# A change to a kernel

A Trainium2 kernel in raw Bass. Each change is traced through the code before it is run; then its result is given, and at the end why.

## The inputs

From the reference program:

~~~python
D_MODEL = 1024
BATCH = 1
SEQ = 2048
DEPTH = 1
MEM_LEN = 256
GLA_HEADS = 4
GLA_DK = D_MODEL // 16
GLA_DV = D_MODEL // 8
GLA_KW = GLA_HEADS * GLA_DK
GLA_WIDTH = GLA_HEADS * GLA_DV
GLA_GATE_RANK = 16
GLA_TAU = 16.0
GLA_CHUNK = 64
CONV_CH = D_MODEL // 4
CONV_WIDTH = 3
XA_HEADS = 4
XA_DH = D_MODEL // 16
XA_WIDTH = XA_HEADS * XA_DH
MIX_WIDTH = GLA_WIDTH + CONV_CH + XA_WIDTH
IN_SIZES = (GLA_KW, GLA_KW, GLA_WIDTH, GLA_WIDTH, GLA_GATE_RANK,
            CONV_CH, CONV_CH, CONV_CH, XA_WIDTH)
IN_COLS = sum(IN_SIZES)
D_FF = 4 * D_MODEL
LN_EPS = 1e-5
RMS_EPS = 1e-6
kernel_name = "hybrid_gla_shortconv_memxattn_deepnorm"
_drawn_inputs = setup_inputs
def setup_inputs(seed: int = 0) -> dict:
    key = jax.random.key(seed)
    ks = jax.random.split(key, 20)
    f32 = jnp.float32
    beta = (8.0 * DEPTH) ** -0.25
    def nrm(k, shape, scale):
        return jax.random.normal(k, shape, f32) * scale
    L = DEPTH
    return {
        "x": jax.random.normal(ks[0], (BATCH, SEQ, D_MODEL), f32),
        "mem": jax.random.normal(ks[1], (BATCH, MEM_LEN, D_MODEL), f32),
        "w_in": nrm(ks[2], (L, D_MODEL, IN_COLS), D_MODEL ** -0.5),
        "w_gate_up": nrm(ks[3], (L, GLA_GATE_RANK, GLA_KW), GLA_GATE_RANK ** -0.5),
        "b_gate": nrm(ks[4], (L, GLA_KW), 0.1),
        "conv_w": nrm(ks[5], (L, CONV_WIDTH, CONV_CH), CONV_WIDTH ** -0.5),
        "gla_norm_g": 1.0 + nrm(ks[6], (L, GLA_DV), 0.02),
        "w_mem_kv": nrm(ks[7], (L, D_MODEL, 2 * XA_WIDTH), D_MODEL ** -0.5),
        "w_out": nrm(ks[8], (L, MIX_WIDTH, D_MODEL), beta * MIX_WIDTH ** -0.5),
        "ln1_g": 1.0 + nrm(ks[9], (L, D_MODEL), 0.02),
        "ln1_b": nrm(ks[10], (L, D_MODEL), 0.02),
        "w_ff1": nrm(ks[11], (L, D_MODEL, D_FF), D_MODEL ** -0.5),
        "w_ff2": nrm(ks[12], (L, D_FF, D_MODEL), beta * D_FF ** -0.5),
        "ln2_g": 1.0 + nrm(ks[13], (L, D_MODEL), 0.02),
        "ln2_b": nrm(ks[14], (L, D_MODEL), 0.02),
    }
def setup_inputs(seed=0):
    import zlib
    import numpy as np
    out = dict(_drawn_inputs(seed))
    spreads = {}
    factors = {'b_gate': 6.1,
     'gla_norm_g': 22.899,
     'ln1_g': 2.734,
     'ln1_b': 2.766,
     'ln2_g': 7.522,
     'ln2_b': 7.883,
     'mem': 3.957,
     'w_mem_kv': 3.886}
    for name, (base, spread) in spreads.items():
        noise = np.random.default_rng([zlib.crc32(name.encode()), seed]).standard_normal(out[name].shape)
        drawn = base * np.exp(spread * noise) if base else spread * noise
        out[name] = __import__('jax').numpy.asarray(drawn.astype(out[name].dtype))
    for name, factor in factors.items():
        out[name] = (out[name] * factor).astype(out[name].dtype)
    return out
~~~

## The kernel

This version passes the check below. Parts that the changes do not touch are left out, as marked.

~~~python
from contextlib import ExitStack
import concourse.bass as bass
from concourse import mybir
F32 = mybir.dt.float32
F32R = mybir.dt.float32r
U8 = mybir.dt.uint8
ALU = mybir.AluOpType
ACT = mybir.ActivationFunctionType
AX_X = mybir.AxisListType.X
P = 128
BLK = 512
CH = 128
NCH = BLK // CH
LEVELS = [1, 2, 4, 8, 16, 32, 64]
DK, DV, HEADS = 64, 128, 4
# ... lines 16 to 25 left out
OB_XA, OB_GLA, OB_USES = 0, 4, 12
AUX_LOW, AUX_GATE, AUX_GLA, AUX_PAIR, AUX_USES = 0, 1, 3, 7, 17
# ... lines 28 to 42 left out
def hybrid_layer(nc, x, mem, w_in, w_gate_up, b_gate, conv_w, gla_norm_g, w_mem_kv, w_out,
                 ln1_g, ln1_b, w_ff1, w_ff2, ln2_g, ln2_b, normed, out):
    S, D = x.shape[1], x.shape[2]
# ... lines 46 to 73 left out
    with ExitStack() as ctx:
        def sb(name, shape, dt=F32):
            return ctx.enter_context(nc.sbuf_tensor(name, shape, dt))
        def sem(name):
            return ctx.enter_context(nc.semaphore(name))
# ... lines 79 to 99 left out
        with ExitStack() as expand:
            def expand_sb(name, shape, dt=F32):
                return expand.enter_context(nc.sbuf_tensor(name, shape, dt))
# ... lines 103 to 115 left out
            with ExitStack() as early:
                early.enter_context(nc.sbuf_tensor("x_hi_first", [P, 3, 7, 512], F32R))
                x_ops2 = early.enter_context(nc.sbuf_tensor("x_ops2", [P, 2048], F32))
                early.enter_context(nc.sbuf_tensor("x_hi_rest", [P, 1536], F32))
                early.enter_context(nc.sbuf_tensor("x_lo_first", [P, 3, 7, 512], F32R))
                early.enter_context(nc.sbuf_tensor("x_lo_part", [P, 1560], F32))
# ... lines 122 to 125 left out
        with ExitStack() as contract:
            def contract_sb(name, shape, dt=F32):
                return contract.enter_context(nc.sbuf_tensor(name, shape, dt))
# ... lines 129 to 144 left out
        v_rows = sb("v_rows", [P, NCH, HEADS * DV])
# ... lines 146 to 154 left out
        q_dec = sb("q_dec", [P, BLK])
        state = sb("state", [P, 2, 2, DV])
        oT = sb("oT", [P, 2, BLK])
# ... lines 158 to 167 left out
        k_dec_rows = xp[:, 0:2, :].rearrange("p a (b n) -> p (a b) n", n=P)
        probs = xpT[:, 0, 0:2 * CH]
        mkT = sb("mkT", [P, 2, M], F32R)
        mv = sb("mv", [P, 2, 256])
        mem_rows = [v_rows[:, 2 * m:2 * m + 2, :].rearrange("p a n -> p (a n)") for m in range(2)]
# ... lines 173 to 188 left out
        ob = ctx.enter_context(nc.psum_tensor("ob", [P, 512], F32))
        aux = ctx.enter_context(nc.psum_tensor("aux", [P, 512], F32))
# ... lines 191 to 196 left out
        ob_done, ob_free = sem("ob_done"), sem("ob_free")
        aux_done, aux_free = sem("aux_done"), sem("aux_free")
# ... lines 199 to 216 left out
        ff.banks, ff.main_banks, ff.sc_banks = [sc[0], sc[1], ob, aux], main_banks, sc_banks
        ff.main, ff.xg_banks = main, [[sc[0], sc[1]], [ob, aux]]
# ... lines 219 to 233 left out
        def mixer_blocks_over(eng):
# ... lines 235 to 238 left out
            eng.wait_ge(aux_done, AUX_USES * NBLK)
# ... lines 240 to 387 left out
        def _(pe):
# ... lines 389 to 394 left out
                        ins = pe.transpose(sc[b][:, P * k:P * k + P], src, ident[:, :])
                    ins.then_inc(sc_done[b], 1)
            def column_quarter(t, j, q):
                if q == 0:
                    pe.wait_ge(lo_done, slot_n(t, j) + 1)
                    pe.wait_ge(main_free[j % 4], turn(t, j))
                hi = w_hi[:, j % RING, :].rearrange("p (k n) -> p k n", k=KT)
                lo = w_lo[:, j % RING, :].rearrange("p (k n) -> p k n", k=KT)
                for k in (2 * q, 2 * q + 1):
                    ins = three(main[j % 4][:, :], hi[:, k, :], lo[:, k, :], xT_hi[:, k, :], xT_lo[:, k, :],
                                k == 0, k == KT - 1)
                if q == 3:
                    ins.then_inc(main_done, 1)
            def column_tile(t, j):
                for q in range(4):
                    column_quarter(t, j, q)
            def row_piece(t, j0, i, c, a_hi, a_lo, kt0):
                j = j0 + i
                if c == 0:
                    pe.wait_ge(lo_done, slot_n(t, j) + 1)
                if i == 0:
                    pe.wait_ge(main_free[c], turn(t, j0))
                hi = w_hi[:, j % RING, :].rearrange("p (k n) -> p k n", k=2)
                lo = w_lo[:, j % RING, :].rearrange("p (k n) -> p k n", k=2)
                tok = slice(P * c, P * c + P)
                for k in range(2):
                    ins = three(main[c][:, :], a_hi[:, kt0 + k, tok], a_lo[:, kt0 + k, tok], hi[:, k, :],
                                lo[:, k, :], i == 0 and k == 0, i == 3 and k == 1)
                if i == 3:
                    ins.then_inc(main_done, 1)
                elif c == 3:
                    ins.then_inc(row_used, 1)
            def output_piece(t, j0, i, c):
                if j0 == J_OUT_A and c == 0:
                    pe.wait_ge(y_ready, 8 * (t - 1) + K_READY[i])
                row_piece(t, j0, i, c, y_hi, y_lo, 2 * K_ORDER[i])
            def aux_turn(t, use):
                pe.wait_ge(aux_free, AUX_USES * t + use)
            def transpose_k(t, hp):
                pe.wait_ge(prep_ready, 2 * t + hp + 1)
                aux_turn(t, AUX_GLA + AUX_PAIR * hp)
                for c in range(NCH):
                    ins = pe.transpose(aux[:, P * c:P * c + P], k_dec[:, CH * c:CH * c + CH], ident[:, :])
                ins.then_inc(aux_done, 1)
            def score(t, hp, c):
                tok = slice(CH * c, CH * c + CH)
                if c == 0:
                    pe.wait_ge(prep_ready, 2 * t + hp + 1)
                for e in range(2):
                    pe.wait_ge(sc_free[e], SC_USES * t + SC_FIRST + SC_GLA + 4 * hp + c)
                for l in range(7):
                    if l == 0:
                        k_side = kT[:, hp, tok]
                    elif l < 6:
                        k_side = k_lev[:, l - 1, tok]
                    else:
                        k_side = k_top[:, c, :]
                    for part in range(2 if l < 6 else 1):
                        keys = slice(64 * part, 64 * part + 64)
                        for e in range(2):
                            head = slice(64 * e, 64 * e + 64)
                            ins = pe.matmul(sc[e][keys, 64 * l:64 * l + 64], k_side[head, keys],
                                            q_lev[head, l, 64 * c:64 * c + 64], start=True, stop=True)
                for part in range(2):
                    keys = slice(64 * part, 64 * part + 64)
                    for e in range(2):
                        head = slice(64 * e, 64 * e + 64)
                        ins = pe.matmul(sc[e][keys, 448:449], gate[head, hp, CH * c + 64 * part:CH * c + 64 * part + 64],
                                        ones[head, 0:1], start=True, stop=True)
                        if part == 1:
                            ins.then_inc(sc_done[e], 1)
            def attend(t, hp, c):
                tok = slice(CH * c, CH * c + CH)
                for e in range(2):
                    pe.wait_ge(sc_free[e], SC_USES * t + SC_FIRST + SC_GLA + 4 * hp + c + 1)
                pe.wait_ge(ob_free, OB_USES * t + OB_GLA + 4 * hp + c)
# ... lines 471 to 481 stand in the diff
                                    v_rows[:, c, DV * (2 * hp + e):DV * (2 * hp + e) + DV], start=True, stop=True)
                ins.then_inc(aux_done, 1)
            def mean_square(t, hp, e):
                aux_turn(t, AUX_GLA + AUX_PAIR * hp + 5 + e)
                pe.wait_ge(sq_ready, 4 * t + 2 * hp + e + 1)
                pe.matmul(aux[:, :], ones[:, :], rr[:, e, :], start=True, stop=True).then_inc(aux_done, 1)
            def xattn_score(t, j):
                if j == 0:
                    for i in range(2):
                        pe.wait_ge(main_free[i], turn(t, J_XQ) + 1)
                for e in range(2):
                    pe.wait_ge(sc_free[e], SC_USES * t + SC_FIRST + SC_XA + 2 * j)
                for i in range(2):
                    for n, (q_part, k_part) in enumerate(((xq_low, mkT), (xqT, mk_low), (xqT, mkT))):
                        for e in range(2):
                            ins = pe.matmul(sc[e][:, M * i:M * i + M], q_part[64 * e:64 * e + 64, i, P * j:P * j + P],
                                            k_part[64 * e:64 * e + 64, i, :], start=n == 0, stop=n == 2)
                            if i == 1 and n == 2:
                                ins.then_inc(sc_done[e], 1)
            def xattn_transpose(t, j):
                pe.wait_ge(xp_ready, 4 * t + j + 1)
                for m in range(2):
                    pe.wait_ge(sc_free[m], SC_USES * t + SC_FIRST + SC_XA + 2 * j + 1)
                    for h in range(4):
                        ins = pe.transpose(sc[m][:, P * h:P * h + P], xp[:, h, P * m:P * m + P], ident[:, :])
                    ins.then_inc(sc_done[m], 1)
            def xattn_attend(t, j):
                pe.wait_ge(sc_free[0], SC_USES * t + SC_FIRST + SC_XA + 2 * j + 2)
                pe.wait_ge(sc_free[1], SC_USES * t + SC_FIRST + SC_XA + 2 * j + 2)
                pe.wait_ge(ob_free, OB_USES * t + OB_XA + j)
                for i in range(2):
                    for m in range(2):
                        for e in range(2):
                            ins = pe.matmul(ob[64 * e:64 * e + 64, P * i:P * i + P],
                                            mv[:, m, P * i + 64 * e:P * i + 64 * e + 64],
                                            xpT[:, m, P * (2 * i + e):P * (2 * i + e) + P],
                                            start=(m == 0), stop=(m == 1))
                ins.then_inc(ob_done, 1)
            def mixer_block(t, with_out):
                def x_transposes(j):
                    pe.wait_ge(x_landed[j], 16 * t)
                    transposes(SC_USES * t + SC_FIRST + SC_XT + j, j)
                if with_out:
                    for piece in range(16):
                        if piece in X_BEFORE:
                            x_transposes(X_BEFORE.index(piece))
                        output_piece(t, J_OUT_A, piece // 4, piece % 4)
                pe.wait_ge(sc_free[0], SC_USES * t + SC_FIRST + 4)
                pe.wait_ge(sc_free[1], SC_USES * t + SC_FIRST + 4)
                aux_turn(t, AUX_LOW)
                for k in range(KT):
                    pe.matmul(aux[0:6 * RANK, :], low[:, k, :], xT_lo[:, k, :], start=k == 0, stop=False)
                    ins = pe.matmul(aux[0:6 * RANK, :], low[:, k, :], xT_hi[:, k, :], start=False, stop=k == KT - 1)
                ins.then_inc(aux_done, 1)
                for i in range(2):
                    column_tile(t, J_XQ + i)
                    aux_turn(t, AUX_GATE + i)
                    pe.matmul(aux[:, :], w_gate[:, P * i:P * i + P], lowT, start=True, stop=True
                              ).then_inc(aux_done, 1)
                column_tile(t, J_Q)
                q_fill = [lambda q=q: column_quarter(t, J_Q + 1, q) for q in range(4)]
                out_fill = [lambda i=i, c=c: output_piece(t, J_OUT_B, i, c) for i in range(4) for c in range(4)]
                k_fill = [lambda q=q: column_quarter(t, J_K, q) for q in range(4)]
                if with_out:
                    fill = q_fill + out_fill + k_fill
                    parts = [(fill[6 * j:6 * j + 4], fill[6 * j + 4:6 * j + 6]) for j in range(4)]
                else:
                    fill = q_fill + k_fill + [lambda j=j, q=q: column_quarter(t, j, q)
                                              for j in (J_K + 1, J_C0, J_H0) for q in range(4)]
                    parts = [(fill[5 * j:5 * j + 4], fill[5 * j + 4:5 * j + 5]) for j in range(4)]
                for j in range(4):
                    xattn_score(t, j)
                    for piece in parts[j][0]:
                        piece()
                    xattn_transpose(t, j)
                    for piece in parts[j][1]:
                        piece()
                    xattn_attend(t, j)
                for j in (J_K + 1, J_C0, J_H0) if with_out else ():
                    column_tile(t, j)
                for i in range(4):
# ... lines 563 to 612 left out
            def values(i, m):
                pe.wait_ge(lo_done, 3 + i)
                for k in range(4):
                    tok = slice(P * m, P * m + P)
                    ins = three(main[2 + m][:, 0:256], y_hi[:, 4 * i + k, tok], y_lo[:, 4 * i + k, tok],
# ... lines 618 to 628 left out
            mem_transposes(1, (ob, aux))
# ... lines 630 to 648 left out
            for piece in range(32):
# ... lines 650 to 656 left out
                elif piece == X_PIECES[1]:
                    pe.wait_ge(ob_free, OB_USES * NBLK)
                    pe.wait_ge(aux_free, AUX_USES * NBLK)
# ... lines 660 to 667 left out
                return
            p = j - 4
            group = {0: 0, 8: 1, 16: 2}.get(p - p % 4)
            if isinstance(t, int) and t == NBLK and p >= 4:
                group = 1
            if p < 0 or group is None or p % 4 == 3:
                eng.wait_ge(main_done, slot_n(t, p) + 1)
            else:
                eng.wait_ge(row_used, 9 * t - 6 + 3 * group + p % 4 + 1)
        @block.scalar
        def _(act):
            def split(t, j):
                if slot_n(t, j) in (2, 3):
                    act.wait_ge(kv_landed[j - 2], 16)
                    act.activation(w_hi[:, j, :], kv_raw[j], ACT.Copy).then_inc(hi_done, 1)
                    return
                act.wait_ge(raw_landed[j % RAW], 16 * (raw_turn(t, j) + 1))
                reuse(act, t, j)
                act.activation(w_hi[:, j % RING, :], raw[:, j % RAW, :], ACT.Copy).then_inc(hi_done, 1)
            def next_split(t, j):
                split(*following(t, j))
            def tile_done(t, j):
                act.wait_ge(main_done, slot_n(t, j) + 1)
            def xT_part(n, uses, b, j):
                act.wait_ge(sc_done[b], uses + 1)
                act.activation(xT_hi[:, 4 * b:4 * b + 4, P * j:P * j + P],
                               sc[b][:, :].rearrange("p (k n) -> p k n", k=4), ACT.Copy).then_inc(xt_hi_done, 1)
            def gate_in(t, i):
                if i < 2 and isinstance(t, int) and t == 0:
                    act.wait_ge(const_done, 3)
                    return
                if i in (2, 5):
                    j = J_H0 if i == 2 else J_H1
                    act.wait_ge(main_free[j % 4], turn(t, j) + 1)
                else:
                    act.wait_ge(yraw_ready, 6 * t + {0: -1, 1: 0, 3: 2, 4: 3}[i])
            def y_part(t, i):
                if i < 2:
                    if not (isinstance(t, int) and t == 0):
                        tile_done(t, J_OUT_B + 3)
                    src = xy_raw[:, i, :]
                    act.wait_ge(ob_free, OB_USES * t + OB_XA + 4)
                else:
                    act.wait_ge(yraw_ready, 6 * t + i - 2 + 1)
                    src = y_raw[:, i % 2, :]
                act.activation(y_hi[:, Y_TILE[i], :], src, ACT.Copy).then_inc(yhi_ready, 1)
            def gate_copy(t, h, steps):
                act.wait_ge(aux_done, AUX_USES * t + AUX_GATE + h + 1)
                act.activation(gate[:, h, :], aux[:, :], ACT.Identity, bias=gate_bias[:, h:h + 1]
                               ).then_inc(aux_free, 1)
                act.wait_ge(aux_free, AUX_USES * t + AUX_GATE + h + 1)
                act.wait_ge(on_ready, 4 * t)
                steps.mark(act.activation(rr[:, h, :], gate[:, h, :], ACT.Abs))
                steps.settle()
                steps.mark(act.activation(rr[:, h, :], rr[:, h, :], ACT.Exp, scale=-1.0))
                steps.settle()
                act.activation(rr[:, h, :], rr[:, h, :], ACT.Ln, bias=ones[:, 0:1]).then_inc(soft_ready, 1)
            def exponentials_q(t, hp):
                act.wait_ge(expo_ready, 4 * t + 2 * hp + 1)
                act.activation(q_lev[:, :, :], q_lev[:, :, :], ACT.Exp, scale=1.0 / TAU).then_inc(exp_ready, 1)
            def exponentials_k(t, hp):
                act.wait_ge(expo_ready, 4 * t + 2 * hp + 2)
                for l in range(1, 6):
                    view = level_view(k_lev[:, l - 1, :], LEVELS[l])[:, :, 0:LEVELS[l]]
                    act.activation(view, view, ACT.Exp, scale=1.0 / TAU)
                act.activation(k_top[:, :, :], k_top[:, :, :], ACT.Exp, scale=1.0 / TAU)
                act.activation(k_dec[:, :], k_dec[:, :], ACT.Exp, scale=1.0 / TAU)
                if hp == 1:
                    act.wait_ge(ob_done, OB_USES * t + OB_GLA + 4)
                act.activation(q_dec[:, :], gate[:, hp, :], ACT.Exp, scale=1.0 / TAU)
                act.activation(decay_last[:, hp, :], b_last[:, hp, :], ACT.Exp, scale=1.0 / TAU).then_inc(exp_ready, 1)
            def copy_k_dec(t, hp):
                act.wait_ge(aux_done, AUX_USES * t + AUX_GLA + AUX_PAIR * hp + 1)
                act.activation(k_dec_rows[:, :, :], aux[:, :].rearrange("p (c n) -> p c n", c=NCH), ACT.Copy
                               ).then_inc(aux_free, 1)
            def copy_o(t, hp, c):
# ... lines 744 to 751 stand in the diff
                for e in range(2):
                    act.activation(rr[:, e, :], oT[:, e, :], ACT.Square).then_inc(sq_ready, 1)
            def inverse_rms(t, hp, e):
                use = AUX_USES * t + AUX_GLA + AUX_PAIR * hp + 5 + e
                act.wait_ge(aux_done, use + 1)
                act.activation(rr[:, e, :], aux[:, :], ACT.Ln, scale=1.0 / DV, bias=eps_rms[:, :]).then_inc(aux_free, 1)
                act.wait_ge(aux_free, use + 1)
                act.activation(rr[:, e, :], rr[:, e, :], ACT.Exp, scale=-0.5).then_inc(rms_ready, 1)
            def sigmoid(t, g, steps):
                tile_done(t, GATE_TILE[g])
                use = (1, 2, 4, 5)[g]
                gate_in(t, use)
                buf = gin[:, use % 2, :]
                steps.mark(act.activation(buf, main[GATE_TILE[g] % 4][:, :], ACT.Exp, scale=-1.0))
                steps.settle()
                steps.mark(act.activation(buf, buf, ACT.Ln, bias=ones[:, 0:1]))
                steps.settle()
                act.activation(buf, buf, ACT.Exp, scale=-1.0).then_inc(gin_ready, 1)
            def conv_c(t, ch):
                j = (J_C0, J_C1)[ch]
                tile_done(t, j)
                gate_in(t, 3 * ch)
                act.activation(gin[:, ch, :], main[j % 4][:, :], ACT.Copy).then_inc(main_free[j % 4], 1)
            def copy_tile(t, j, dst, scale=1.0):
                tile_done(t, j)
                act.activation(dst, main[j % 4][:, :], ACT.Copy, scale=scale).then_inc(main_free[j % 4], 1)
            def normalise(t, c, steps):
                act.wait_ge(ln_stats, 4 * (t - 1) + c + 1)
                steps.mark(act.activation(rstd[:, c:c + 1], mvar[:, c, 1:2], ACT.Ln, bias=eps_ln[:, :]))
                steps.settle()
                steps.mark(act.activation(rstd[:, c:c + 1], rstd[:, c:c + 1], ACT.Exp, scale=-0.5))
                steps.settle()
                steps.mark(act.activation(nmean[:, c:c + 1], nmean[:, c:c + 1], ACT.Copy, scale=rstd[:, c:c + 1]))
                steps.settle()
                act.activation(rows[:, c, :], rows[:, c, :], ACT.Identity, scale=rstd[:, c:c + 1],
                               bias=nmean[:, c:c + 1]).then_inc(ln_out, 1)
            def mixer_block(t, with_out, steps):
                if with_out:
                    for j in range(4):
                        for b in range(2):
                            xT_part(8 * t + 4 + 2 * j + b, SC_USES * t + SC_FIRST + SC_XT + j, b, j)
                        if j > 0:
                            next_split(t, J_OUT_A + j - 1)
                    next_split(t, J_OUT_A + 3)
                act.wait_ge(aux_done, AUX_USES * t + AUX_LOW + 1)
                act.wait_ge(y_ready, 8 * t)
                act.activation(lowT, aux[0:6 * RANK, :], ACT.Copy).then_inc(gate_hi, 1)
                if not with_out:
                    split(0, J_Q)
                    split(0, J_Q + 1)
                for i in range(2):
                    tile_done(t, J_XQ + i)
                    act.activation(xqT[:, i, :], main[i][:, :], ACT.Copy, scale=DK ** -0.5).then_inc(xq_hi_ready, 1)
                    gate_copy(t, i, steps)
                    next_split(t, J_XQ + i)
                copy_tile(t, J_Q, qT[:, 0, :], DK ** -0.5)
                next_split(t, J_Q)
                for j in range(4):
                    act.wait_ge(xmax_ready, 4 * t + j + 1)
                    for e in range(2):
                        act.wait_ge(sc_done[e], SC_USES * t + SC_FIRST + SC_XA + 2 * j + 1)
                        for i in range(2):
                            ins = act.activation(xp[:, 2 * i + e, :], sc[e][:, M * i:M * i + M], ACT.Exp,
                                                 bias=xnmax[:, 2 * e + i:2 * e + i + 1],
                                                 accum_out=xsum[:, 2 * i + e:2 * i + e + 1])
                        ins.then_inc(sc_free[e], 1)
                    act.wait_ge(sc_done[0], SC_USES * t + SC_FIRST + SC_XA + 2 * j + 2)
                    act.activation(xpT[:, 0, :], sc[0][:, :], ACT.Copy).then_inc(sc_free[0], 1)
                    if j == 0:
                        copy_tile(t, J_Q + 1, qT[:, 1, :], DK ** -0.5)
                        next_split(t, J_Q + 1)
                    elif with_out:
                        next_split(t, J_OUT_B + j - 1)
                    elif j >= 2:
                        copy_tile(t, J_K + j - 2, kT[:, j - 2, :])
                        next_split(t, J_K + j - 2)
# ... lines 828 to 830 left out
                    act.wait_ge(ob_done, OB_USES * t + OB_XA + j + 1)
                    act.activation(xy_raw[:, :, P * j:P * j + P], ob[:, 0:2 * P].rearrange("p (i n) -> p i n", i=2),
                                   ACT.Copy).then_inc(ob_free, 1)
# ... lines 834 to 851 left out
                copy_tile(t, J_V, v_rows[:, 0, :])
                next_split(t, J_V + 2)
                for i in range(1, 4):
                    copy_tile(t, J_V + i, v_rows[:, i, :])
# ... lines 856 to 893 left out
            def mem_part(m, b):
                bank = (sc[b], (ob, aux)[b])[m]
# ... lines 896 to 899 left out
                act.activation(y_hi[:, 4 * b:4 * b + 4, P * m:P * m + P], bank.rearrange("p (k n) -> p k n", k=4),
                               ACT.Copy).then_inc(xt_hi_done, 1)
# ... lines 902 to 904 left out
            def keys_copy(i):
                act.wait_ge(main_done, i + 1)
                act.activation(mkT[:, i, :], main[i][:, 0:M], ACT.Copy).then_inc(mk_hi_ready, 1)
            def values_copy(m):
                act.wait_ge(main_done, 3 + m)
                act.activation(mv[:, m, :], main[2 + m][:, 0:256], ACT.Copy).then_inc(main_free[2 + m], 1)
# ... lines 911 to 924 left out
            for i in range(3):
                act.activation(low[:, :, 2 * RANK * i:2 * RANK * i + RANK], low_raw, ACT.Copy).then_inc(low_hi_done, 1)
            act.activation(w_gate[:, :], w_gate_raw, ACT.Copy).then_inc(low_hi_done, 1)
# ... lines 928 to 976 left out
        def _(dve):
            def split(t, j):
                dve.wait_ge(hi_done, slot_n(t, j) + 1)
                src = kv_raw[j] if slot_n(t, j) in (2, 3) else raw[:, j % RAW, :]
                dve.tensor_tensor(w_lo[:, j % RING, :], src, w_hi[:, j % RING, :].bitcast(F32),
                                  ALU.subtract).then_inc(lo_done, 1)
            def next_split(t, j):
                split(*following(t, j))
            def tile_done(t, j):
                dve.wait_ge(main_done, slot_n(t, j) + 1)
            def xT_part(n, b, j):
                dve.wait_ge(xt_hi_done, n + 1)
                dst = (slice(None), slice(4 * b, 4 * b + 4), slice(P * j, P * j + P))
                dve.tensor_tensor(xT_lo[dst], sc[b][:, :].rearrange("p (k n) -> p k n", k=4), xT_hi[dst].bitcast(F32),
                                  ALU.subtract).then_inc(sc_free[b], 1)
            def log_decays(t, hp, steps):
                dve.wait_ge(soft_ready, 2 * t + hp + 1)
                steps.mark(dve.scalar_tensor_tensor(out=gate[:, hp, :], in0=gate[:, hp, :], scalar=0.0,
                                                    in1=rr[:, hp, :], op0=ALU.min, op1=ALU.subtract))
                steps.settle()
                for c in range(NCH):
                    steps.mark(dve.tensor_tensor_scan(gate[:, hp, CH * c:CH * c + CH], ones[:, :],
                                                      gate[:, hp, CH * c:CH * c + CH], 0.0, ALU.mult, ALU.add))
                steps.settle()
                steps.mark(dve.tensor_copy(b_last[:, hp, :], gate[:, hp, CH - 1:BLK:CH]))
                steps.settle()
            def exponents_q(t, hp):
                for l, s in enumerate(LEVELS):
                    b = level_view(gate[:, hp, :], s)
                    ref = b[:, :, s - 1:s].to_broadcast([P, BLK // (2 * s), s])
                    ins = dve.tensor_tensor(q_lev[:, l, :].rearrange("p (n w) -> p n w", w=s), b[:, :, s:2 * s], ref,
                                            ALU.subtract)
                ins.then_inc(expo_ready, 1)
            def k_side(l):
                s = LEVELS[l]
                return k_top[:, :, :] if l == 6 else level_view(k_lev[:, l - 1, :], s)[:, :, 0:s]
            def exponents_k(t, hp):
                for l in range(1, 7):
                    s = LEVELS[l]
                    b = level_view(gate[:, hp, :], s)
                    ref = b[:, :, s - 1:s].to_broadcast([P, BLK // (2 * s), s])
                    dve.tensor_tensor(k_side(l), ref, b[:, :, 0:s], ALU.subtract)
                dve.tensor_tensor(k_dec[:, :].rearrange("p (c w) -> p c w", w=CH),
                                  b_last[:, hp, :].unsqueeze(2).to_broadcast([P, NCH, CH]),
                                  gate[:, hp, :].rearrange("p (c w) -> p c w", w=CH), ALU.subtract
                                  ).then_inc(expo_ready, 1)
            def decayed(t, hp):
                for j in (J_Q + hp, J_K + hp):
                    dve.wait_ge(main_free[j % 4], turn(t, j) + 1)
                dve.wait_ge(exp_ready, 4 * t + 2 * hp + 1)
                for l, s in enumerate(LEVELS):
                    dst = q_lev[:, l, :].rearrange("p (n w) -> p n w", w=s)
                    dve.tensor_tensor(dst, dst, level_view(qT[:, hp, :], s)[:, :, s:2 * s], ALU.mult)
                dve.wait_ge(exp_ready, 4 * t + 2 * hp + 2)
                dve.tensor_tensor(gate[:, hp, :], qT[:, hp, :], kT[:, hp, :], ALU.mult)
                for l, s in enumerate(LEVELS[1:], 1):
                    dve.tensor_tensor(k_side(l), k_side(l), level_view(kT[:, hp, :], s)[:, :, 0:s], ALU.mult)
                dve.tensor_tensor(q_dec[:, :], q_dec[:, :], qT[:, hp, :], ALU.mult)
                dve.tensor_tensor(k_dec[:, :], k_dec[:, :], kT[:, hp, :], ALU.mult).then_inc(prep_ready, 1)
            def mask_scores(t, hp, c, steps):
                use = SC_USES * t + SC_FIRST + SC_GLA + 4 * hp + c + 1
                if isinstance(t, int) and t == 0 and hp == 0 and c == 0:
                    dve.wait_ge(const_done, 3)
                for e in range(2):
                    dve.wait_ge(sc_done[e], use)
                    steps.mark(dve.tensor_scalar(probs[:, CH * e:CH * e + CH], ident[:, :], sc[e][:, 448:449],
                                                 None, ALU.mult))
                steps.settle()
                steps.mark(dve.tensor_copy(level_view(probs[0:64, :], 64)[:, :, 64:128], sc_banks[0:64, :, 384:448]))
                for l, s in enumerate(LEVELS[:6]):
                    steps.settle()
                    dve.nop(nofuse=True)
                    dst = probs.rearrange("p (e n w) -> p e n w", e=2, w=2 * s)[:, :, :, s:2 * s]
                    mask = masks[:, l, :].rearrange("p (e n w) -> p e n w", e=2, w=s)
                    src = sc_banks[:, :, 64 * l:64 * l + 64].rearrange("p e (n w) -> p e n w", w=s)
                    if l < 5:
                        steps.mark(dve.copy_predicated(dst, mask, src))
                        continue
                    for e in range(2):
                        dve.copy_predicated(dst[:, e], mask[:, e], src[:, e]).then_inc(sc_free[e], 1)
            def update_state(t, hp, c):
                dve.wait_ge(aux_done, AUX_USES * t + AUX_GLA + AUX_PAIR * hp + 1 + c + 1)
                for e in range(2):
                    r = slice(64 * e, 64 * e + 64)
                    ins = dve.scalar_tensor_tensor(out=state[r, hp, e, :], in0=state[r, hp, e, :],
                                                   scalar=decay_last[r, hp, c:c + 1], in1=aux[r, 0:DV],
                                                   op0=ALU.mult, op1=ALU.add)
                ins.then_inc(aux_free, 1)
            def normalise_o(t, hp, e):
                dve.wait_ge(rms_ready, 4 * t + 2 * hp + e + 1)
                dve.scalar_tensor_tensor(out=oT[:, e, :], in0=oT[:, e, :], scalar=rms_g[:, 0:1], in1=rr[:, e, :],
                                         op0=ALU.mult, op1=ALU.mult).then_inc(on_ready, 1)
            def y_low(t, i):
                src = xy_raw[:, i, :] if i < 2 else y_raw[:, i % 2, :]
                dve.wait_ge(yhi_ready, 8 * t + i + 1)
                dve.tensor_tensor(y_lo[:, Y_TILE[i], :], src, y_hi[:, Y_TILE[i], :].bitcast(F32), ALU.subtract
                                  ).then_inc(y_ready, 1)
            def silu(t, g):
                j, use = GATE_TILE[g], (1, 2, 4, 5)[g]
                buf = gin[:, use % 2, :]
                dve.wait_ge(gin_ready, 4 * t + g + 1)
                dve.tensor_tensor(buf, buf, main[j % 4][:, :], ALU.mult).then_inc(main_free[j % 4], 1)
            def y_place(t, i):
                dve.wait_ge(y_ready, 8 * t + max(i - 1, 2))
            def gated(t, g):
                j, use, i = GATE_TILE[g], (1, 2, 4, 5)[g], (3, 4, 6, 7)[g]
                dve.wait_ge(on_ready, 4 * t + g + 1)
                dve.wait_ge(main_free[j % 4], turn(t, j) + 1)
                y_place(t, i)
                dve.tensor_tensor(y_raw[:, i % 2, :], oT[:, g % 2, :], gin[:, use % 2, :], ALU.mult
                                  ).then_inc(yraw_ready, 1)
            def conv_input(t, ch, j, steps):
                steps.mark(dve.tensor_copy(u[:, ch, 0:2], u[:, ch, BLK:BLK + 2]))
                steps.settle()
                tile_done(t, j)
                c_tile = J_C0 if ch == 0 else J_C1
                dve.wait_ge(main_free[c_tile % 4], turn(t, c_tile) + 1)
                dve.tensor_tensor(u[:, ch, 2:BLK + 2], gin[:, ch, :], main[j % 4][:, :], ALU.mult
                                  ).then_inc(main_free[j % 4], 1)
            def conv(t, ch, j, steps):
                acc = y_raw[:, ch, :]
                h_tile = J_H0 if ch == 0 else J_H1
                dve.wait_ge(main_free[h_tile % 4], turn(t, h_tile) + 1)
                y_place(t, 2 + 3 * ch)
                steps.mark(dve.tensor_scalar(acc, u[:, ch, 0:BLK], taps[:, ch, 0:1], None, ALU.mult))
                for w in (1, 2):
                    steps.settle()
                    steps.mark(dve.scalar_tensor_tensor(out=acc, in0=u[:, ch, w:w + BLK], scalar=taps[:, ch, w:w + 1],
                                                        in1=acc, op0=ALU.mult, op1=ALU.add))
                steps.settle()
                tile_done(t, j)
                dve.tensor_tensor(acc, acc, main[j % 4][:, :], ALU.mult).then_inc(yraw_ready, 1)
                dve.wait_ge(yraw_ready, 6 * t + 3 * ch + 1)
                dve.tensor_copy(xmax[:, 0:1], main[j % 4][:, 0:1]).then_inc(main_free[j % 4], 1)
            def output_tile(t, j0, half, c):
                tile_done(t, j0 + c)
                if half == 0:
                    dve.wait_ge(res_landed[c], 16 * t)
                dst = rows[:, c, 512 * half:512 * half + 512]
                dve.scalar_tensor_tensor(out=dst, in0=dst, scalar=ALPHA, in1=main[c][:, :],
                                         op0=ALU.mult, op1=ALU.add).then_inc(main_free[c], 1)
            def statistics(t, j0, c, steps):
                dve.wait_ge(main_free[c], turn(t, j0) + 1)
                for i in range(2):
                    steps.mark(dve.bn_stats(stats[:, c, i, :], rows[:, c, 512 * i:512 * i + 512]))
                steps.settle()
                dve.nop(nofuse=True)
                steps.mark(dve.bn_aggr(mvar[:, c, :], stats[:, c, :, :]))
                steps.settle()
                dve.tensor_scalar(nmean[:, c:c + 1], mvar[:, c, 0:1], -1.0, None, ALU.mult).then_inc(ln_stats, 1)
            def query_low(t, i):
                dve.wait_ge(xq_hi_ready, 2 * t + i + 1)
                if t == 0:
                    dve.wait_ge(const_done, 3)
                    dve.wait_ge(low_hi_done, 4)
                else:
                    dve.wait_ge(yraw_ready, 6 * t)
                dve.scalar_tensor_tensor(out=xq_low[:, i, :], in0=main[i][:, :], scalar=DK ** -0.5,
                                         in1=xqT[:, i, :].bitcast(F32), op0=ALU.mult, op1=ALU.subtract
                                         ).then_inc(main_free[i], 1)
            def softmax_max(t, j, steps):
# ... lines 1138 to 1151 left out
            def mixer_block(t, with_out, steps):
# ... lines 1153 to 1162 left out
                dve.tensor_tensor(lowT[64:96, :], aux[64:96, :], lowT[64:96, :].bitcast(F32), ALU.subtract
# ... lines 1164 to 1266 left out
            dve.memset(state[:, :, :, :], 0.0)
            dve.memset(u[:, :, :], 0.0)
            def mem_part(m, b):
                dve.wait_ge(xt_hi_done, 2 * m + b + 1)
                dst = (slice(None), slice(4 * b, 4 * b + 4), slice(P * m, P * m + P))
                bank = (sc[b], (ob, aux)[b])[m]
# ... lines 1273 to 1421 left out
    use = PIECE_USE[q]
# ... lines 1423 to 1452 left out
def x_parts(ff, q, part):
    kt, tok = q // 2, slice(256 * (q % 2), 256 * (q % 2) + 256)
    o = slice(0, 3) if part == 0 else slice(3, 7)
    ops = ff.x_ops_of[piece_set(q)][:, 256:2048].rearrange("p (o n) -> p o n", o=7)
    return ops[:, o, :], ff.x_hi[:, kt, o, tok], ff.x_lo[:, kt, o, tok]
def x_high(act, ff, q, part):
# ... lines 1459 to 1465 left out
    act.activation(hi, ops, ACT.Copy).then_inc(ff.x_hi_done, 1)
# ... lines 1467 to 1480 left out
def slot_high(act, ff, m):
# ... lines 1482 to 1501 left out
    act.activation(hi, slot_tile(ff, m), ACT.Copy).then_inc(ff.hi_done, 1)
# ... lines 1503 to 1529 left out
def feed_forward(nc, block, ff, w1_v, w2_rows, normed, out_rows, ln1_g, ln1_b, ln2_g, ln2_b, HALF, NT):
# ... lines 1531 to 1562 left out
    def back_tile(r):
        at, o = (slice(2 * (r % 2), 2 * (r % 2) + 2), X_OF[r // 2])
# ... lines 1565 to 1574 left out
    def place(hf, p):
        return PRODUCTS * hf + SEQUENCE[hf].index(p)
    def product_done(hf, p):
        return EXPAND_SLOTS + KF * (place(hf, p) + 1)
    @block.sync
    def _(sp):
# ... lines 1581 to 1583 left out
        def load(hf, p, k):
            s = KF * place(hf, p) + k
# ... lines 1586 to 1651 left out
        for c in range(TAIL, NT):
            for d in range(2):
                cols = slice(512 * d, 512 * d + 512)
# ... lines 1655 to 1658 left out
    def _(pool):
        pool.wait_ge(ff.xg_done, 2 * X_STEPS)
        load_x_blocks(pool, ff, normed, X_STEPS)
        for chunk in range(HALF_CHUNKS):
# ... lines 1663 to 1667 left out
            kt, tok = chunk // 2, slice(256 * (chunk % 2), 256 * (chunk % 2) + 256)
            pool.dma_start(ff.xop_dram[:, kt, :, tok], ff.x_ops[:, 256:2048].rearrange("p (o n) -> p o n", o=7)
# ... lines 1670 to 1718 left out
    def _(pe):
        three = three_products(pe)
        def expand(chunk):
            a, b = pairs[chunk % 2], pairs[1 - chunk % 2]
            for o in range(PRODUCTS):
# ... lines 1724 to 1746 left out
                for f in range(2):
                    cols = slice(P * f, P * f + P)
# ... lines 1749 to 1753 left out
        def piece(hf, p, k, t):
            hi, lo = slot_place(ff, EXPAND_SLOTS + KF * place(hf, p) + k)
            bank = groups[p % 2][t]
            tok = slice(P * t, P * t + P)
            return three(bank[:, :], hi[:, tok], lo[:, tok], hi[:, 512:1024], lo[:, 512:1024],
                         p in STARTS and k == 0, k == KF - 1, onto=p not in STARTS)
        def contract(hf, p):
# ... lines 1761 to 1766 left out
            else:
                pe.wait_ge(fo_free, 4 * (place(hf, p) - 1))
            for k in range(KF):
# ... lines 1770 to 1773 left out
                pe.wait_ge(lo_done, FIRST + EXPAND_SLOTS + KF * place(hf, p) + k + 1)
                for t in range(4):
                    if hf == 1 and p == 6 and k == 0:
                        pe.wait_ge(fo_free, 4 * place(hf, p) - 4 + t + 1)
# ... lines 1778 to 1781 left out
        for hf in range(2):
            for p in SEQUENCE[hf]:
                contract(hf, p)
                if hf == 1 and p == 4:
                    for k in range(KF - BY_TILE, KF):
                        pe.wait_ge(lo_done, FIRST + EXPAND_SLOTS + KF * place(hf, p) + k + 1)
# ... lines 1788 to 1801 left out
    def _(act):
        def snapshot(chunk, i, src):
# ... lines 1804 to 1808 left out
            act.activation(tile[:, :, :], src[:, :, :], ACT.Copy).then_inc(snap_done, 1)
# ... lines 1810 to 1814 left out
        def x_back_high(r):
# ... lines 1816 to 1818 left out
            act.activation(hi, raw, ACT.Copy).then_inc(x_back_hi, 1)
# ... lines 1820 to 1885 left out
    def _(dve):
# ... lines 1887 to 1927 left out
        def add(hf, p, t):
            c, d, dst = acc_tile(hf, p, t)
            dve.wait_ge(init_done, 16 * hf + INIT_ORDER.index((c, d)) + 1)
            if p in SAME_TILE[hf]:
                dve.wait_ge(fo_free, 4 * place(hf, SAME_TILE[hf][p]) + t + 1)
# ... lines 1933 to 1998 left out
        def scaled(hf, c, step, n, ready):
            dve.wait_ge(step, n)
            dve.wait_ge(ln_step, 2 * (NT * hf + c) + 2)
            for d in range(2):
                cols = slice(512 * d, 512 * d + 512)
                dve.scalar_tensor_tensor(out=acc[hf][:, c, cols], in0=acc[hf][:, c, cols], scalar=rstd[:, c:c + 1],
                                         in1=b2_row[:, cols], op0=ALU.mult, op1=ALU.add).then_inc(ready, 1)
        def residual_scaled(hf, i):
            c, d = INIT_ORDER[i]
            cols = slice(512 * d, 512 * d + 512)
# ... lines 2009 to 2012 left out
        def residual_shifted(hf, i):
            c, d = INIT_ORDER[i]
            cols = slice(512 * d, 512 * d + 512)
# ... lines 2016 to 2092 left out
    B, S, D = inputs["x"].shape
# ... lines 2094 to 2098 left out
~~~

## The check

Each version is built for the chip and then run in the instruction-level simulator with its race detector on. The run must end, and the outputs must be finite and agree with the reference within bounds. A version can fail by a data race, a semaphore race, a deadlock, NaN or inf, wrong values, a read of memory that it has not written, or a refusal by the build. The simulator fills memory that was never written with NaN and refuses most reads of bytes that still belong to an earlier tile.

## Change 1, to the kernel above

~~~diff
--- before.py
+++ after.py
@@ -471,11 +471,13 @@
                 aux_turn(t, AUX_GLA + AUX_PAIR * hp + 1 + c)
                 if hp == 0:
                     pe.wait_ge(main_free[c], turn(t, J_V) + 1)
+                place = (ob[:, 0:CH], aux[:, 256:256 + CH])
                 for e in range(2):
                     vh = v_rows[:, c, DV * (2 * hp + e):DV * (2 * hp + e) + DV]
-                    pe.matmul(ob[:, DV * e:DV * e + CH], vh, probs[:, CH * e:CH * e + CH], start=True, stop=False)
-                    ins = pe.matmul(ob[:, DV * e:DV * e + CH], state[:, hp, e, :], q_dec[:, tok],
-                                    start=False, stop=True)
+                    pe.matmul(place[e], vh, probs[:, CH * e:CH * e + CH], start=True, stop=False)
+                for e in range(2):
+                    head = slice(64 * e, 64 * e + 64)
+                    ins = pe.matmul(place[e], state[head, hp, e, :], q_dec[head, tok], start=False, stop=True)
                 ins.then_inc(ob_done, 1)
                 for e in range(2):
                     ins = pe.matmul(aux[64 * e:64 * e + 64, 0:DV], k_dec_rows[:, c, 64 * e:64 * e + 64],
@@ -744,8 +746,8 @@
                 act.wait_ge(ob_done, OB_USES * t + OB_GLA + 4 * hp + c + 1)
                 if c == 0:
                     act.wait_ge(yraw_ready, 6 * t + 3 * hp)
-                act.activation(oT[:, :, CH * c:CH * c + CH], ob[:, 0:2 * CH].rearrange("p (e n) -> p e n", e=2),
-                               ACT.Copy).then_inc(ob_free, 1)
+                act.activation(oT[:, 0, CH * c:CH * c + CH], ob[:, 0:CH], ACT.Copy)
+                act.activation(oT[:, 1, CH * c:CH * c + CH], aux[:, 256:256 + CH], ACT.Copy).then_inc(ob_free, 1)
             def square(t, hp):
                 act.wait_ge(on_ready, 4 * t + 2 * hp)
                 act.wait_ge(ob_free, OB_USES * t + OB_GLA + 4 * hp + 4)
~~~

### Trace

1. Diff inventory.
 - `attend`: new tuple `place = (ob[:, 0:CH], aux[:, 256:256 + CH])`. The head-1 output moves from `ob` columns 128:256 to `aux` columns 256:384.
 - `attend`: the two value matmuls issue first, then the two state matmuls, which now contract 64 partitions (`head`) instead of 128. `ob_done` stays on the last state matmul.
 - `copy_o`: one ACT copy from `ob` becomes two, from `ob[:, 0:128]` and `aux[:, 256:384]`. `ob_free` rides on the second. No semaphore is added.

2. Does dropping half of the state contraction change the value? `dve.memset(state[:, :, :, :], 0.0)` zeroes everything, and `update_state` writes only `state[r, hp, e, :]` with `r = slice(64 * e, 64 * e + 64)`. For e=0, partitions 64..127 stay 0, so the removed half contributed nothing. The sum is unchanged. Operands `state[head]` and `q_dec[head]` share start partition 0 or 64, a legal row position, and the outputs start at partition 0. This closes on those lines.

3. Do the two row tiles share a bank? State e=0 uses rows 0..63 into `ob`; e=1 uses rows 64..127 into `aux`. Each tensor is [P, 512] fp32, 2048 bytes per partition, hence one bank each. The two row tiles write different banks, so they do not meet.

4. Does an accumulation flag clear another group? The value matmul e=1 opens `aux` with `start=True`, and the state matmul e=1 closes it. Only then does `pe.matmul(aux[64 * e:64 * e + 64, 0:DV], ...start=True, stop=True)` clear the bank's bits. That clears bits, not data, and nothing accumulates onto 256:384 afterwards. In `ob` there is one group at a time. Values survive.

5. Capacity and reuse of the new columns: 256:384 lies within 512. For hp=0, c=0, `transpose_k` filled all 512 columns of `aux`; `copy_k_dec` reads them and increments `aux_free`, and `aux_turn(t, AUX_GLA + AUX_PAIR * hp + 1 + c)` waits for use index 3+0+1 = 4, so that copy is done before the new write. For c=1 the wait is 5 on `aux_free`, plus `ob_free` at 12t+4+1, which is the c=0 second copy. For c=3 the waits are 7 and 12t+7. The next overwrite of 256:384 is ordered after its ACT read. `mean_square` waits for `sq_ready`, whose producer `square` waits `ob_free` at +4. Also ordered.

6. What does PE do between the `ob_done` increment and the ACT read? After `ins.then_inc(ob_done, 1)` the printed tail runs directly: for e=0 and e=1, `aux[64 * e:64 * e + 64, 0:DV]` is written from `k_dec_rows`, then `ins.then_inc(aux_done, 1)`. No wait stands between. ACT, in `copy_o`, waits `ob_done` at 12t+4+4hp+c+1; at t=0, hp=0, c=0 that is 5. It then reads `ob` and then `aux[:, 256:384]`. Nothing makes PE wait for that read before writing columns 0:128, and nothing makes ACT wait for `aux_done`. The bytes differ (columns 0:128 against 256:384), but the bank and all four quadrants are the same.

7. Does disjointness of columns excuse it? The Trainium skill (PSUM) says any pairing of two engines among TensorE write, ScalarE and VectorE accesses on one bank and quadrant raises a collision, disjoint columns included, and tells authors to guard by bank and quadrant. It does not close. In the old code ACT read only `ob` here, and the PE writes were in `aux`.

8. Is there a second pair? `update_state` waits `aux_done` at 17t+3+7hp+1+c+1 and reads `aux[r, 0:DV]` on VectorE. ACT reads `aux[:, 256:384]` on `ob_done` alone. Neither waits for the other: `ob_free` is awaited by PE for the next chunk and `aux_free` likewise. ACT spends its first instruction on `ob`, which pushes its `aux` read toward the time of the state matmuls and the DVE read. ScalarE read against VectorE read also counts as a collision by the same page. This repeats for all 8 (hp, c) trips per block.

9. Remaining places. ACT is strict FIFO and the first copy reads `ob` ahead of the second, which carries `ob_free`; counts per chunk remain one. The increments of `ob_done` and `aux_done` are unchanged, so no wait starves. Every column ACT reads was written by step 4's matmuls. No NaN or unwritten read follows.

10. Forecast: arithmetic, counts and bank ownership across chunks hold, but within each chunk the ACT read of `aux` is unordered with the PE writes and the DVE read of the same bank. The first to be met is PE's `k_dec_rows` matmul against the ACT copy at t=0, hp=0, c=0, with DVE against ACT close behind. Whether the check needs actual overlap or only missing order is the sole residual doubt. A PSUM bank conflict is expected.

Verdict before the run: it fails with a data race (chance of passing: 12 in 100).

### Result

The version failed with a data race.

~~~text
PsumBankConflict: PSUM bank conflict (core 0): Activation READ(aux) and the earlier PE WRITE(aux) both use PSUM bank 7, partitions 0-31, and nothing orders them: the earlier instruction is PE instruction #621 and engine Activation is only synchronized with PE instructions through #620.
Prior Instruction I-1258 :  PE Matmult out=[dt.float32@aux_set:[[512, 64], [1, 128]]] in=[dt.float32@v_rows_set:[[2048, 128], [1, 128]], dt.float32@xp_set:[[1024, 128], [1, 64]]] start_tensor_calc=True stop_tensor_calc=True tile_size=(128, 64) tile_position=(0, 0) 
Current Instruction I-6217 : ACT Activation out=[dt.float32@oT_set+512:[[1024, 128], [1, 128]]] in=[dt.float32@aux_set+256:[[512, 128], [1, 128]], 0, 1, 0] func=ActivationFunctionType.Copy  update:S[ob_free]++1
~~~

## Trying a fix

Step 6 found this: PE #621 (I-1258) is the `k_dec_rows` matmul, #620 the state matmul carrying `ob_done`, and I-6217 the second copy in `copy_o`. Step 8's VectorE read needs order too; waiting for `update_state`'s `aux_free` supplies both, with the separate banks kept.

~~~diff
--- before.py
+++ after.py
@@ -748,4 +748,5 @@
                     act.wait_ge(yraw_ready, 6 * t + 3 * hp)
                 act.activation(oT[:, 0, CH * c:CH * c + CH], ob[:, 0:CH], ACT.Copy)
+                act.wait_ge(aux_free, AUX_USES * t + AUX_GLA + AUX_PAIR * hp + 1 + c + 1)
                 act.activation(oT[:, 1, CH * c:CH * c + CH], aux[:, 256:256 + CH], ACT.Copy).then_inc(ob_free, 1)
             def square(t, hp):
~~~

At t=0, hp=0, c=0 the wait is for 5, reached by `update_state`, which itself waited for `aux_done`; both PE writes and the VectorE read therefore precede the copy. The next chunk's PE writes wait for `ob_free`, so later `aux_free` increments follow the copy. The risk is a deadlock: the left-out VectorE order could put work needing a later ACT instruction ahead of `update_state`. That seems unlikely, since `attend` needs the update early. Chance of passing: 80 in 100.

The patched version passed the check.

The patched version passed the check, so the wait closes the reported pair, and the deadlock that the forecast feared from left-out lines did not occur; it was not run on a chip. It cures the fault by order and keeps both separate banks and the halved contraction. Given up is any overlap of the second copy with the `k_dec_rows` writes and `update_state`. The wait's effect on the VectorE pair was not tested alone.

## Why change 1 failed

The deciding rule is the Trainium skill's, on PSUM: accesses of two engines must be kept apart by bank and quadrant, not by address. The check applies it as missing order, whether or not the accesses overlap in time.

The earlier kernel was protected because `copy_o` read only `ob`, so no ScalarE read met the `aux` accesses that follow `ob_done`. A chip is exposed too: the skill reports errors and wrong data when such accesses overlap. Whether these overlap in time was not run.

The trace in hindsight. Steps 6 and 7 decided it, and both hold. Step 8 has two slips of wording. "On `ob_done` alone" leaves out the `yraw_ready` wait at c == 0. "The state matmuls" holds only for the `k_dec_rows` matmuls that feed `update_state`, since those that read `state` are over when `ob_done` arrives. The doubt in step 10, whether overlap or only missing order is needed, is settled by "nothing orders them". Step 8's second pair, the DVE read against the ACT read, was not reported. The patched version orders it through `aux_free`, with the DVE read first. That it would have failed alone is not run.

To carry over. When a matmul result moves into a PSUM bank that other instructions already use, check that the new write and the new read are each ordered against every other engine's access to the same bank and quadrant, even where the columns are disjoint. A semaphore set before a later PE write to that bank does not cover that write.
